# A change to a kernel

A Trainium2 kernel in Tile. Each change is traced through the code before it is run; then its result is given, and at the end why.

## The inputs

From the reference program:

~~~python
D_MODEL = 1024
BATCH = 1
SEQ = 512
DEPTH = 2
GRID_W = 64
CTX_LEN = 256
HEAD_DIM = 64
A_HEADS = 6
A_KV_HEADS = 2
WINDOW = 128
WIN_BLK = 128
B_HEADS = 4
B_QK_DIM = 32
C_HEADS = 6
NA_KH = 8
NA_KW = 16
Q_BLK = 128
N_MOD = 6
D_FF_RAW = -(-8 * D_MODEL // 3)
D_FF = -(-D_FF_RAW // 256) * 256
MIX_WIDTH = (A_HEADS + B_HEADS + C_HEADS) * HEAD_DIM
A_Q_W = A_HEADS * HEAD_DIM
A_KV_W = A_KV_HEADS * HEAD_DIM
B_QK_W = B_HEADS * 2 * B_QK_DIM
B_V_W = B_HEADS * HEAD_DIM
C_W = C_HEADS * HEAD_DIM
PROJ_WIDTH = A_Q_W + 2 * A_KV_W + 2 * B_QK_W + B_V_W + 3 * C_W
ROPE_BASE = 10000.0
LN_EPS = 1e-5
NEG_INF = -1e30
kernel_name = "hybrid_dit_parallel_head_groups"
_drawn_inputs = setup_inputs
def setup_inputs(seed: int = 0) -> dict:
    key = jax.random.key(seed)
    ks = jax.random.split(key, 24)
    f32 = jnp.float32
    beta = (8.0 * DEPTH) ** -0.25
    def nrm(k, shape, scale):
        return jax.random.normal(k, shape, f32) * scale
    return {
        "x": nrm(ks[0], (BATCH, SEQ, D_MODEL), 1.0),
        "c": nrm(ks[1], (BATCH, D_MODEL), 1.0),
        "ctx": nrm(ks[2], (BATCH, CTX_LEN, D_MODEL), 1.0),
        "c_ctx": nrm(ks[3], (D_MODEL,), 1.0),
        "w_ada": nrm(ks[4], (DEPTH, D_MODEL, N_MOD * D_MODEL), 0.5 * D_MODEL ** -0.5),
        "b_ada": nrm(ks[5], (DEPTH, N_MOD * D_MODEL), 0.02),
        "w_in": nrm(ks[6], (DEPTH, D_MODEL, PROJ_WIDTH), D_MODEL ** -0.5),
        "w_o": nrm(ks[7], (DEPTH, MIX_WIDTH, D_MODEL), beta * MIX_WIDTH ** -0.5),
        "sink": nrm(ks[8], (DEPTH, A_HEADS), 0.5),
        "lam_q1": nrm(ks[9], (DEPTH, B_QK_DIM), 0.1),
        "lam_k1": nrm(ks[10], (DEPTH, B_QK_DIM), 0.1),
        "lam_q2": nrm(ks[11], (DEPTH, B_QK_DIM), 0.1),
        "lam_k2": nrm(ks[12], (DEPTH, B_QK_DIM), 0.1),
        "subln_g": 1.0 + nrm(ks[13], (DEPTH, HEAD_DIM), 0.02),
        "na_bias": nrm(ks[14], (DEPTH, C_HEADS, 2 * NA_KH - 1, 2 * NA_KW - 1), 0.1),
        "ln1_g": 1.0 + nrm(ks[15], (DEPTH, D_MODEL), 0.02),
        "ln1_b": nrm(ks[16], (DEPTH, D_MODEL), 0.02),
        "w_ffn_in": nrm(ks[17], (DEPTH, D_MODEL, 2 * D_FF), D_MODEL ** -0.5),
        "w_ffn_out": nrm(ks[18], (DEPTH, D_FF, D_MODEL), beta * D_FF ** -0.5),
        "ln2_g": 1.0 + nrm(ks[19], (DEPTH, D_MODEL), 0.02),
        "ln2_b": nrm(ks[20], (DEPTH, D_MODEL), 0.02),
    }
def setup_inputs(seed=0):
    import zlib
    import numpy as np
    out = dict(_drawn_inputs(seed))
    spreads = {}
    factors = {'ctx': 3.431,
     'b_ada': 5.31,
     'sink': 64.0,
     'lam_q1': 8.0,
     'lam_k1': 8.0,
     'lam_q2': 8.0,
     'lam_k2': 8.0,
     'subln_g': 52.56,
     'na_bias': 64.0}
    for name, (base, spread) in spreads.items():
        noise = np.random.default_rng([zlib.crc32(name.encode()), seed]).standard_normal(out[name].shape)
        drawn = base * np.exp(spread * noise) if base else spread * noise
        out[name] = jnp.asarray(drawn.astype(out[name].dtype))
    for name, factor in factors.items():
        out[name] = (out[name] * factor).astype(out[name].dtype)
    return out
~~~

## The kernel

This version passes the check below. Parts that the changes do not touch are left out, as marked.

~~~python
import math
from contextlib import ExitStack
import numpy as np
import concourse.bass as bass
import concourse.tile as tile
from concourse import mybir
from concourse._compat import with_exitstack
F32 = mybir.dt.float32
F32R = mybir.dt.float32r
BF16 = mybir.dt.bfloat16
AF = mybir.ActivationFunctionType
ALU = mybir.AluOpType
AX = mybir.AxisListType
P = 128
D = 1024
KD = 8
SEQ = 512
CTX = 256
NT = SEQ + CTX
DEPTH = 2
DFF = 2816
KF = 22
NEG = -1e30
EPS = 1e-5
ALPHA = (2.0 * DEPTH) ** 0.25
QS = {"a": 0.125, "b": 32.0 ** -0.5, "c": 0.125}
PROJ = [("ak", 0), ("aq", 0), ("av", 0), ("aq", 1), ("aq", 2)]
# ... lines 28 to 31 left out
PROJ_COL = {"aq": 0, "ak": 384, "av": 512, "bq": 640, "bk": 896, "bv": 1152, "cq": 1408, "ck": 1792, "cv": 2176}
NPROJ = len(PROJ)
H0 = 0
G0 = 12288
VR, VSL = G0, 1536
QR, QSL = VR + 3 * VSL, 1536
KR, KSL = QR + 2 * QSL, 1536
# ... lines 39 to 41 left out
RTOT = W0 + 2 * WSL
SM = {}
# ... lines 44 to 47 left out
NSM = _c
def ffn_out_blocks(l):
    if l == 0:
        return [(f, k) for half in range(2) for f in range(KD) for k in range(11 * half, 11 * half + 11)]
    return [(f, k) for f in range(KD) for k in range(KF)]
@with_exitstack
def hybrid_dit_kernel(ctx: ExitStack, tc, xc, small, cbc, w_ada, w_in, w_o, w_fi, w_fo, cbias, rope, consts, out):
    nc = tc.nc
    cp = ctx.enter_context(tc.tile_pool(name="cp", bufs=1))
    pp = ctx.enter_context(tc.tile_pool(name="pp", bufs=3))
    tp = ctx.enter_context(tc.tile_pool(name="tp", bufs=4))
    rp = ctx.enter_context(tc.tile_pool(name="rp", bufs=3))
    st = ctx.enter_context(tc.tile_pool(name="st", bufs=16))
    dp = ctx.enter_context(tc.tile_pool(name="dp", bufs=1, space=bass.MemoryType.DRAM))
    ps = ctx.enter_context(tc.tile_pool(name="ps", bufs=1, space=bass.MemoryType.PSUM))
    R = cp.tile([P, RTOT], F32R, name="R")
    OZ = cp.tile([P, KD, NT], F32, name="OZ")
    RB = cp.tile([P, 2048], F32, name="RB")
    MK = cp.tile([P, 640], F32, name="MK")
    ident = cp.tile([P, P], F32, name="ident")
    bones = cp.tile([P, P], F32, name="bones")
    ones32 = cp.tile([P, 32], F32, name="ones32")
    mean_w = cp.tile([P, P], F32, name="mean_w")
    sm = cp.tile([P, NSM - 256], F32, name="sm")
    cs32 = cp.tile([P, KD, 32], F32, name="cs32")
    mod = [cp.tile([P, 2, 48], F32, name=f"mod{l}") for l in range(DEPTH)]
    ab = cp.tile([P, DEPTH, 2, 2, 2, KD], F32, name="ab")
    gp = cp.tile([P, DEPTH, 2, 2, KD], F32, name="gp")
    lam = cp.tile([P, DEPTH], F32, name="lam")
    nsink = cp.tile([P, 12], F32, name="nsink")
    gs = cp.tile([P, DEPTH], F32, name="gs")
    epsb = cp.tile([P, 1], F32, name="epsb")
    def G():
        return ps.tile([P, 512], F32, tag="g", name="g", bufs=2)
    def X():
        return ps.tile([P, 512], F32, tag="x", name="x", bufs=2)
    def SB():
        return ps.tile([P, 1024], F32, tag="s", name="s", bufs=2)
    x2d = dp.tile([KD, P, SEQ], F32, name="x2d")
    def T():
        return tp.tile([P, 512], F32, tag="t", name="t")
    def PT_(n=NT):
        return pp.tile([P, NT], F32, tag="P", name="P")[:, 0:n]
    def S1(n=1):
        return st.tile([P, 4], F32, tag="s", name="s")[:, 0:n]
    def smc(name, off=0, n=None):
        c, w = SM[name]
        return sm[:, c + off:c + off + (w - off if n is None else n)]
    def rows(base, stride):
        def f(k, part, c0, n):
            o = base + (2 * k + part) * stride + c0
            return R[:, o:o + n]
        return f
# ... lines 101 to 104 left out
    ADA_PROJ = {}
# ... lines 106 to 111 left out
    for n in range(NPROJ):
        chunks.append(("in", 0, n))
        chunks += [("ada", 0, c) for c in ADA_PROJ[n]]
    chunks += [("o", 0, f) for f in range(KD)]
    ada1 = 0
    for hf in range(2):
        for i in range(22 * hf, 22 * hf + 22):
            chunks.append(("fi", 0, i))
            if i >= 6 and ada1 < 48:
                chunks.append(("ada", 1, ada1))
                ada1 += 1
        for i in range(11 * hf, 11 * hf + 11):
            chunks.append(("fo", 0, i))
            if ada1 < 48 and hf == 0:
                chunks.append(("ada", 1, ada1))
                ada1 += 1
    assert ada1 == 48
    chunks += [("fo2", 0, i) for i in range(11, 22)]
    chunks += [("in", 1, i) for i in range(NPROJ)]
    chunks += [("o", 1, f) for f in range(KD)]
    chunks += [("fi", 1, i) for i in range(44)]
    chunks += [("fo", 1, i) for i in range(22)]
    src = {"ada": w_ada, "in": w_in, "o": w_o, "fi": w_fi, "fo": w_fo, "fo2": w_fo}
    pos = {c: i for i, c in enumerate(chunks)}
    wnext = {}
    _w = [c for c in chunks if c[0] != "ada"]
    for i, c in enumerate(_w[:-1]):
        wnext[c] = _w[i + 1]
    DEST = {("o", 0, 2): G0, ("o", 0, 3): EV0, ("o", 0, 4): QR, ("o", 0, 5): QR + 2048, ("o", 0, 6): QR + 4096,
            ("o", 0, 7): G0 + 2048,
            ("o", 1, 2): 8192, ("o", 1, 3): 10240, ("o", 1, 4): G0, ("o", 1, 5): QR, ("o", 1, 6): QR + 2048,
            ("o", 1, 7): QR + 4096,
            ("in", 1, 0): PT0, ("in", 1, 2): PT0 + 2048}
    for l in range(2):
        DEST.update({("fi", l, 2): PT0, ("fi", l, 3): PT0 + 2048, ("fi", l, 4): PT0 + 4096, ("fi", l, 5): EV0})
    for i in range(4):
        DEST[("fo", 1, 16 + i)] = 2048 * i
    RAW = 3
    raw = {}
    split = {}
    state = {"dma": 0, "slot": 0, "last": -1, "w": None}
    owner = {}
    def load_to(i):
        while state["dma"] < min(i, len(chunks)):
            j = state["dma"]
            kind, l, n = chunks[j]
            t = rp.tile([P, 1024], F32, tag="raw", name="raw")
            nc.sync.dma_start(out=t, in_=src[kind][l, n])
            raw[j] = t
            state["dma"] += 1
    def split_one(key):
        j = pos[key]
        kind, l, n = key
        load_to(j + 1)
        t = raw.pop(j)
        if key in DEST:
            o = DEST[key]
        else:
            o = W0 + (state["slot"] % 2) * WSL
            state["slot"] += 1
            owner[o] = key
        hi, lo = R[:, o:o + 1024], R[:, o + 1024:o + 2048]
        sc = 0.125 if kind == "in" and PROJ[n][0] in ("aq", "cq") else 1.0
        nc.scalar.activation(out=hi, in_=t, func=AF.Copy, scale=sc)
        nc.vector.scalar_tensor_tensor(out=lo, in0=t, scalar=sc, in1=hi.bitcast(F32), op0=ALU.mult, op1=ALU.subtract)
        split[key] = (o, hi, lo)
    def chunk(key, pre=True):
        j = pos[key]
        if j > state["last"]:
            state["last"] = j
        if key not in split:
            split_one(key)
        o, hi, lo = split[key]
        assert key in DEST or owner[o] == key, key
        if state["w"] != key:
            state["w"] = key
            if pre and key in wnext:
                presplit(wnext[key])
            load_to(state["last"] + 1 + RAW)
        return hi, lo
    def presplit(key):
        if key not in split and pos[key] < state["dma"] + 1 and pos[key] - state["last"] <= RAW:
            split_one(key)
    def raw_chunk(key):
        j = pos[key]
        assert j > state["last"], (key, chunks[state["last"]])
        state["last"] = j
        load_to(j + 1)
        t = raw.pop(j)
        load_to(j + RAW)
        return t
    def mm(outp, lhsT, rhs, start, stop):
        nc.tensor.matmul(out=outp, lhsT=lhsT, rhs=rhs, start=start, stop=stop)
    def gemm_step(wh, wl, kk, src_, k, c0, nn, outp, first, last):
        a, b = wh[:, kk * P:(kk + 1) * P], wl[:, kk * P:(kk + 1) * P]
        mh, ml = src_(k, 0, c0, nn), src_(k, 1, c0, nn)
        mm(outp, a, mh, first, False)
        mm(outp, a, ml, False, False)
        mm(outp, b, mh, False, last)
        return 3 * 0.2165 * nn / 512
    deferred = []
    def flush_deferred():
        while deferred:
            deferred.pop(0)()
    def weave(main, side, lead=0.0):
        tm, ts = 0.0, -lead
        side = iter(side)
        alive = True
        for q in main:
            tm += q
            while alive and ts <= tm:
                try:
                    ts += next(side)
                except StopIteration:
                    alive = False
        for _ in side:
            pass
    def drain(g):
        for _ in g:
            pass
    def ada_pe(c):
        t = raw_chunk(("ada", 0, c))
        b = G()
        for k in range(KD):
            g = k % 4
            nc.tensor.matmul(out=b[32 * g:32 * g + 32, 0:P], lhsT=cs32[:, k, :], rhs=t[:, k * P:(k + 1) * P],
                             start=(k < 4), stop=(k >= 4), tile_position=(0, 32 * g))
        a = T()[:, 0:P]
        nc.scalar.copy(out=a, in_=b[:, 0:P])
        def fin():
            nc.tensor.transpose(out=b[:, 0:P], in_=a, identity=ident)
            r = S1(2)
            nc.vector.tensor_reduce(out=r, in_=b[:, 0:P].rearrange("p (g m) -> p m g", g=4)[:, 0:2, :], axis=AX.X, op=ALU.add)
            nc.vector.tensor_scalar(out=mod[0][:, :, c], in0=r, scalar1=smc("b_ada", c, 1),
                                    scalar2=1.0 if c // 8 in (1, 4) else 0.0, op0=ALU.add, op1=ALU.add)
        return fin
    def ada_dve(c):
        t = raw_chunk(("ada", 1, c))
        for s in range(2 if c < 16 else 1):
            nc.vector.tensor_tensor_reduce(out=T().bitcast(BF16), in0=t, in1=RB[:, 1024 * s:1024 * s + 1024], scale=1.0,
                                           scalar=smc("b_ada", 48 + c, 1), op0=ALU.mult, op1=ALU.add,
                                           accum_out=mod[1][:, s, c:c + 1])
        if c in (15, 39):
            v = mod[1][:, :, c - 7:c + 1] if c == 15 else mod[1][:, 0, c - 7:c + 1]
            nc.vector.tensor_scalar(out=v, in0=v, scalar1=1.0, scalar2=None, op0=ALU.add)
    def modc(l, s, which, f):
        c = 8 * which + f
        return mod[l][:, s, c:c + 1]
    def lnp(l, which):
        return smc("ln", l * 32 + which * 8, 8)
    def make_ab(l, ln, s, ml, scx, shx):
        g, b = lnp(l, 2 * ln), lnp(l, 2 * ln + 1)
        sc = mod[ml][:, s, 8 * scx:8 * scx + 8]
        sh = mod[ml][:, s, 8 * shx:8 * shx + 8]
        nc.vector.tensor_tensor(out=ab[:, l, ln, s, 0, :], in0=g, in1=sc, op=ALU.mult)
        t = st.tile([P, 8], F32, tag="s8", name="s8", bufs=2)
        nc.vector.tensor_tensor(out=t, in0=b, in1=sc, op=ALU.mult)
        nc.vector.tensor_tensor(out=ab[:, l, ln, s, 1, :], in0=t, in1=sh, op=ALU.add)
    def make_gate(l, w):
        ns = 2 if l == 0 else 1
        c = 16 if w == 0 else 40
        nc.vector.tensor_scalar(out=gp[:, l, w, 0:ns, :], in0=mod[l][:, 0:ns, c:c + 8], scalar1=1.0 / ALPHA, scalar2=None, op0=ALU.mult)
    class Sums:
        t = None
        def get(self):
            if self.t is None:
                self.t = SB()
            return self.t
    def resid(l, w, f, s, c0, n, acc, sb):
        z = OZ[:, f, c0:c0 + n]
        nc.vector.scalar_tensor_tensor(out=z, in0=acc, scalar=gp[:, l, w, s, f:f + 1], in1=z, op0=ALU.mult, op1=ALU.add)
        q = T()[:, 0:n]
        nc.scalar.activation(out=q, in_=z, func=AF.Square)
        def sums():
            j = f % 4
            for o, v in ((0, z), (512, q)):
                nc.tensor.matmul(out=sb.get()[32 * j:32 * j + 32, o:o + n], lhsT=ones32, rhs=v,
                                 start=(f < 4), stop=(f >= 4), tile_position=(0, 32 * j))
        deferred.append(sums)
    def ln(l, w, s, c0, n, sb, last=False):
        hd = h_sq if (l == 1 and w == 0) else h_nt
        su, sq = sb.get()[:, 0:n], sb.get()[:, 512:512 + n]
        t1, t2 = T()[:, 0:n], T()[:, 0:n]
        nc.scalar.copy(out=t1, in_=su)
        nc.scalar.copy(out=t2, in_=sq)
        yield 1.2 * n / 512
        mm(su, mean_w, t1, True, True)
        mm(sq, mean_w, t2, True, True)
        m2 = T()[:, 0:n]
        nc.scalar.activation(out=m2, in_=su, func=AF.Square)
        nc.vector.tensor_tensor(out=m2, in0=sq, in1=m2, op=ALU.subtract)
        nc.vector.tensor_scalar(out=m2, in0=m2, scalar1=0.0, scalar2=EPS / ALPHA ** 2, op0=ALU.max, op1=ALU.add)
        nc.scalar.activation(out=m2, in_=m2, func=AF.Sqrt)
        rs, mr = PT_(n), PT_(n)
        nc.vector.reciprocal(out=rs, in_=m2)
        nc.vector.tensor_tensor(out=mr, in0=su, in1=rs, op=ALU.mult)
        yield 3.5 * n / 512
        for f in range(KD):
            z = OZ[:, f, c0:c0 + n]
            nc.vector.tensor_tensor(out=z, in0=z, in1=rs, op=ALU.mult)
            nc.vector.tensor_tensor(out=z, in0=z, in1=mr, op=ALU.subtract)
            if last:
                o = T()[:, 0:n]
                nc.scalar.activation(out=o, in_=z, func=AF.Identity, scale=lnp(l, 2)[:, f:f + 1], bias=lnp(l, 3)[:, f:f + 1])
                nc.sync.dma_start(out=out[f, :, c0:c0 + n], in_=o)
                yield 1.4 * n / 512
                continue
            A, B = ab[:, l, w, s, 0, f:f + 1], ab[:, l, w, s, 1, f:f + 1]
            hi, lo = hd(f, 0, c0, n), hd(f, 1, c0, n)
            t = T()[:, 0:n]
            nc.vector.tensor_scalar(out=t, in0=z, scalar1=A, scalar2=B, op0=ALU.mult, op1=ALU.add)
            nc.scalar.copy(out=hi, in_=t)
            nc.vector.tensor_tensor(out=lo, in0=t, in1=hi.bitcast(F32), op=ALU.subtract)
            if w == 0 or s == 0:
                nc.gpsimd.tensor_scalar(out=z, in0=z, scalar1=lnp(l, 2 * w)[:, f:f + 1], scalar2=lnp(l, 2 * w + 1)[:, f:f + 1],
                                        op0=ALU.mult, op1=ALU.add)
                if w == 1:
                    nc.sync.dma_start(out=x2d[f], in_=z)
            yield 2.3 * n / 512
    scr = {}
    done = set()
    def perm_q(a):
        return a.rearrange("p (r j c) -> p j r c", r=8, j=4)
    def out_q(a):
        return a.rearrange("p (j r c) -> p j r c", j=4, r=8)
    def c_order(o, i):
        i4 = i.rearrange("p (r c) -> p r c", c=64)[:, :, 8:56].rearrange("p r (t c) -> p t r c", c=16)
        ie = i.rearrange("p (r e c) -> p r e c", r=8, c=8)[:, :, 0:8:7, :]
        return ((o[:, 0:384].rearrange("p (t r c) -> p t r c", r=8, c=16), i4),
                (o[:, 384:512].rearrange("p (r e c) -> p r e c", r=8, c=8), ie))
    ev_i = [0]
    def ev_slot():
        o = EV0 + (ev_i[0] % 2) * EVSL
        ev_i[0] += 1
        return o
    vslot = {}
    v_i = [0]
    vuse = {}
    def proj(l, n, only=None, pre=True):
        kind, i = PROJ[n]
        grp, typ = kind
        key = (l, kind, i)
        wh, wl = chunk(("in", l, n), pre)
        streams = [(0, 0, SEQ)]
        if l == 0 or typ != "q":
            streams.append((1, SEQ, CTX))
        if only is not None:
            streams = [q for q in streams if q[0] in only]
        if typ == "v":
            if key not in vslot:
                vs = VR + (v_i[0] % 3) * VSL
                v_i[0] += 1
                while vuse.get(vs, 0) > 0:
                    yield None
                vuse[vs] = (6 if grp == "a" else 2) * (2 if l == 0 else 1)
                vslot[key] = vs
            vs = vslot[key]
        elif key not in scr:
            scr[key] = dp.tile([P, 2, NT], F32R, name=f"scr_{l}_{kind}_{i}")
        final = streams[-1][0] == 1 or (l == 1 and typ == "q")
        for s, c0, nn in streams:
            acc = G()[:, 0:nn]
            for k in range(KD):
                yield gemm_step(wh, wl, k, h_nt, k, c0, nn, acc, k == 0, k == KD - 1)
                if k == 3:
                    flush_deferred()
            if typ == "v":
                t = T()
                if s == 0 and grp == "c":
                    for dv, sv in c_order(t, acc):
                        nc.scalar.copy(out=dv, in_=sv)
                else:
                    nc.scalar.copy(out=t[:, 0:nn], in_=acc)
                def vfin(t=t, s=s, nn=nn, vs=vs, key=key):
                    b2 = G()
                    nk = nn // P
                    for q in range(nk):
                        nc.tensor.transpose(out=b2[:, q * P:(q + 1) * P], in_=t[:, q * P:(q + 1) * P], identity=ident)
                    k0 = 0 if s == 0 else 4
                    V = R[:, vs:vs + VSL].rearrange("p (k h t d) -> p k h t d", k=6, h=2, t=2)
                    iv = b2[:, 0:nn].rearrange("p (k h d) -> p k h d", h=2, d=64)
                    nc.scalar.copy(out=V[:, k0:k0 + nk, :, 0, :], in_=iv)
                    nc.vector.tensor_tensor(out=V[:, k0:k0 + nk, :, 1, :], in0=iv,
                                            in1=V[:, k0:k0 + nk, :, 0, :].bitcast(F32), op=ALU.subtract)
                    if s == 1:
                        done.add(key)
                deferred.append(vfin)
                continue
            eo = ev_slot()
            hi, lo = R[:, eo:eo + nn], R[:, eo + nn:eo + 2 * nn]
            sc = QS["b"] if kind == "bq" else 1.0
            if s == 0 and grp in "ab":
                o = 0 if grp == "a" else 1024
                cos, sin = RB[:, o:o + 512], RB[:, o + 512:o + 1024]
                sw = T()
                q = T()
                m = [(a + 16) % 32 if grp == "a" else a ^ 8 for a in range(32)]
                nc.vector.stream_shuffle(out=sw, in_=acc, mask=m)
                nc.vector.tensor_tensor(out=q, in0=acc, in1=cos, op=ALU.mult)
                nc.gpsimd.tensor_tensor(out=sw, in0=sw, in1=sin, op=ALU.mult)
                nc.vector.tensor_tensor(out=q, in0=q, in1=sw, op=ALU.add)
                nc.scalar.activation(out=hi, in_=q, func=AF.Copy, scale=sc)
                nc.vector.scalar_tensor_tensor(out=lo, in0=q, scalar=sc, in1=hi.bitcast(F32), op0=ALU.mult, op1=ALU.subtract)
            elif s == 0 and typ == "q":
                nc.scalar.copy(out=out_q(hi), in_=perm_q(acc))
                nc.vector.tensor_tensor(out=out_q(lo), in0=perm_q(acc), in1=out_q(hi).bitcast(F32), op=ALU.subtract)
            elif s == 0:
                for (hv, sv), (lv, _) in zip(c_order(hi, acc), c_order(lo, acc)):
                    nc.scalar.copy(out=hv, in_=sv)
                    nc.vector.tensor_tensor(out=lv, in0=sv, in1=hv.bitcast(F32), op=ALU.subtract)
            else:
                nc.scalar.activation(out=hi, in_=acc, func=AF.Copy, scale=sc)
                nc.vector.scalar_tensor_tensor(out=lo, in0=acc, scalar=sc, in1=hi.bitcast(F32), op0=ALU.mult, op1=ALU.subtract)
            nc.sync.dma_start(out=scr[key][:, :, c0:c0 + nn].bitcast(F32),
                              in_=R[:, eo:eo + 2 * nn].rearrange("p (t n) -> p t n", t=2).bitcast(F32))
        if typ != "v" and final:
            done.add(key)
        if n == 10:
            nc.vector.memset(RB[:, 1792:2048], 0.0)
    q_i, k_i = [0], [0]
    qs, ks = {}, {}
    cb_i = [0]
    cbs = {}
    def heads(l):
        out_ = []
        for h in range(6):
            out_.append(("a", h))
        for h in range(4):
            out_.append(("b", h))
        for h in range(6):
            out_.append(("c", h))
        return out_
    def needs(l, grp, h):
        if grp == "a":
            return [(l, "ak", 0), (l, "aq", h // 2)]
        return [(l, grp + "k", h // 2), (l, grp + "q", h // 2)]
    def load_head(l, grp, h):
        nq = NT if l == 0 else SEQ
        qsl = QR + (q_i[0] % 2) * QSL
        q_i[0] += 1
# ... lines 452 to 454 left out
        if grp == "b":
# ... lines 456 to 459 left out
            Q = R[:, qsl:qsl + 2 * NT].rearrange("p (m n) -> p m n", m=2)
            K = R[:, ksl:ksl + 2 * NT].rearrange("p (m n) -> p m n", m=2)
# ... lines 462 to 471 left out
        if grp == "c" or h % 3 == 0:
            ksl = KR + (k_i[0] % 2) * KSL
            k_i[0] += 1
            K = R[:, ksl:ksl + 2 * NT].rearrange("p (m n) -> p m n", m=2)
# ... lines 476 to 484 left out
    def load_bias(l, h):
        o = (cb_i[0] % 2) * 768
        cb_i[0] += 1
        cbs[(l, h)] = o
        nc.sync.dma_start(out=RB[:, o:o + 768], in_=cbias[l, h])
    class Unit:
        pass
    def attn(l):
# ... lines 493 to 505 left out
        def load_upto(i, force):
            while loaded[0] <= min(i, len(hl) - 1):
                g, h = hl[loaded[0]]
                ok = all(x in done for x in needs(l, g, h))
                if not ok:
                    return False
                load_head(l, g, h)
                loaded[0] += 1
            return True
        def scores(u):
            PF = u.S = SB()
# ... lines 517 to 533 left out
            K = [R[:, ksl + e * NT:ksl + (e + 1) * NT] for e in range(2)]
# ... lines 535 to 540 left out
            if g == "a":
                w = list(range(max(b - 1, 0), min(b + 1, 3) + 1))
                W = P * len(w)
# ... lines 544 to 565 left out
        def rowmax(u):
            u.P = PT_()
            u.sum = S1()
            u.nm = S1()
            sv = u.S[:, u.sp:u.sp + u.n]
            if u.grp == "b":
                nc.vector.tensor_reduce(out=u.nm, in_=sv, axis=AX.X, op=ALU.max, negate=True)
                return
            ov = u.P[:, 0:u.n]
            if isinstance(u.mask, tuple):
                t, o, sd = u.mask
                half = u.n // 2
                mv = t[:, o:o + half].rearrange("p (t n) -> p t n", t=1)
                mv = bass.AP(tensor=mv.tensor, offset=mv.offset, ap=[list(mv.ap[0]), [sd, 2], [1, half]])
                sv = sv.rearrange("p (t n) -> p t n", t=2)
                ov = ov.rearrange("p (t n) -> p t n", t=2)
            else:
                mv = u.mask
            init = 3.0e38
            u.ne = u.n
            if u.grp == "a":
                init = nsink[:, l * 6 + u.h:l * 6 + u.h + 1]
                nc.gpsimd.tensor_copy(out=u.P[:, u.n:u.n + 1], in_=init)
                u.ne = u.n + 1
            nc.vector.tensor_tensor_reduce(out=ov, in0=sv, in1=mv, scale=-1.0, scalar=init, op0=ALU.add, op1=ALU.min,
                                           accum_out=u.nm)
        def expo(u):
            if u.grp == "b":
                nc.scalar.activation(out=u.P[:, 0:u.n], in_=u.S[:, u.sp:u.sp + u.n], func=AF.Exp, bias=u.nm, accum_out=u.sum)
            else:
                pv = u.P[:, 0:u.ne]
                nc.scalar.activation(out=pv, in_=pv, func=AF.Exp, scale=-1.0, bias=u.nm, accum_out=u.sum)
        def norm(u, prev):
            r = S1()
            nc.vector.reciprocal(out=r, in_=u.sum)
            pv = u.P[:, 0:u.n]
            if u.grp != "b":
                nc.vector.tensor_scalar(out=pv, in0=pv, scalar1=r, scalar2=None, op0=ALU.mult)
                return
            if u.m == 0:
                u.r = r
                return
            c1 = S1()
            nc.vector.tensor_tensor(out=c1, in0=r, in1=lam[:, l:l + 1], op=ALU.mult)
            nc.vector.tensor_scalar(out=pv, in0=pv, scalar1=c1, scalar2=None, op0=ALU.mult)
            nc.vector.scalar_tensor_tensor(out=pv, in0=prev.P[:, 0:u.n], scalar=prev.r, in1=pv, op0=ALU.mult, op1=ALU.subtract)
        PT = R[:, PT0:PT0 + 6144].rearrange("p (t k q) -> p t k q", t=2, k=6)
        def transp(u):
            k = u.kts
            if len(k) == 4 and k[1] - k[0] == 1:
                grps = [(0, 4, None)]
            elif len(k) == 2:
                grps = [(0, 2, 1)]
            elif len(k) == 6:
                grps = [(0, 3, 1), (3, 3, 1)]
            else:
                nw = len(k) - 2
                grps = [(0, nw, k[1] - k[0]), (nw, 2, 1)]
            qc = slice(u.b * P, (u.b + 1) * P)
            los = []
            bk = None
            for i0, n, sd in grps:
                if bk is None or len(k) > 4:
                    bk, off = X(), 0
                iv = bk[:, off:off + n * P]
                for i in range(n):
                    nc.tensor.transpose(out=iv[:, i * P:(i + 1) * P], in_=u.P[:, (i0 + i) * P:(i0 + i + 1) * P], identity=ident)
                off += n * P
                ovs = []
                for t in range(2):
                    if sd is None:
                        base = PT[:, t, k[i0]:k[i0] + 1, qc]
                        ov = bass.AP(tensor=base.tensor, offset=base.offset,
                                     ap=[list(base.ap[0]), [(k[2] - k[0]) * 512, 2], [512, 2], [1, P]])
                    else:
                        ov = PT[:, t, k[i0]:k[i0] + sd * (n - 1) + 1:sd, qc]
                    ovs.append(ov)
                if sd is None:
                    iv = iv.rearrange("p (a k q) -> p a k q", a=2, k=2)
                else:
                    iv = iv.rearrange("p (k q) -> p k q", q=P)
                nc.scalar.copy(out=ovs[0], in_=iv)
                los.append((ovs[1], iv, ovs[0]))
            return los
        def transp_lo(los):
            for o, iv, h in los:
                nc.vector.tensor_tensor(out=o, in0=iv, in1=h.bitcast(F32), op=ALU.subtract)
        def av(u):
            g, h = u.grp, u.h
            if g == "a":
                vs, hh = vslot[(l, "av", 0)], h // 3
                ot = h // 2
            elif g == "b":
                vs, hh = vslot[(l, "bv", h // 2)], h % 2
                ot = 3 + h // 2
            else:
                vs, hh = vslot[(l, "cv", h // 2)], h % 2
                ot = 5 + h // 2
            vuse[vs] -= 1
            V = R[:, vs:vs + VSL].rearrange("p (k h d) -> p k h d", k=6, h=2)
            ab_ = X()
            pieces = []
            if u.s == 1:
                nq = 256
                for i in range(2):
                    pieces.append((4 + i, PT[:, :, i, 0:256], ab_[:, 0:256]))
            else:
                nq = 512
                for kt in (4,):
                    pieces.append((kt, PT[:, :, kt, :], ab_[:, :]))
                for kt in range(4):
                    if g == "a":
                        q0, q1 = max(kt - 1, 0) * P, (min(kt + 1, 3) + 1) * P
                        pieces.append((kt, PT[:, :, kt, q0:q1], ab_[:, q0:q1]))
                    elif g == "b":
                        pieces.append((kt, PT[:, :, kt, :], ab_[:, :]))
                    elif kt < 3:
                        pieces.append((kt, PT[:, :, kt, kt * P:(kt + 2) * P], ab_[:, kt * P:(kt + 2) * P]))
                    else:
                        pieces.append((kt, PT[:, :, kt, :].rearrange("p t (b q) -> p t b q", q=P)[:, :, 0:4:3, :],
                                       ab_[:, :].rearrange("p (b q) -> p b q", q=P)[:, 0:4:3, :]))
            if u.s == 0:
                pieces.append((5, PT[:, :, 5, :], ab_[:, :]))
            for i, (kt, pv, ov) in enumerate(pieces):
                for t in range(2):
                    mm(ov, V[:, kt, hh, :], pv[:, t], i == 0 and t == 0, i == len(pieces) - 1 and t == 1)
            a = 64 * (h % 2)
            t = T()
            nc.scalar.copy(out=t[0:64, 0:nq], in_=ab_[64:128, 0:nq])
            o = OZ[a:a + 64, ot, (0 if u.s == 0 else SEQ):(SEQ if u.s == 0 else NT)]
            i0, i1 = ab_[0:64, 0:nq], t[0:64, 0:nq]
            if g == "c" and u.s == 0:
                o, i0, i1 = perm_q(o), out_q(i0), out_q(i1)
            nc.vector.tensor_tensor(out=o, in0=i0, in1=i1, op=ALU.add)
            ocount[(l, ot)] = ocount.get((l, ot), 0) + 1
            if ocount[(l, ot)] == (4 if l == 0 else 2):
                if ot == 4:
                    b_norm()
                    odone[(l, 3)] = odone[(l, 4)] = True
                elif ot != 3:
                    odone[(l, ot)] = True
        def b_norm():
            for k in (3, 4):
                for c0, n in ((0, SEQ),) + (((SEQ, CTX),) if l == 0 else ()):
                    q = T()[:, 0:n]
                    bb = X()[:, 0:n]
                    z = OZ[:, k, c0:c0 + n]
                    nc.scalar.activation(out=q, in_=z, func=AF.Square)
                    nc.tensor.matmul(out=bb, lhsT=bones, rhs=q, start=True, stop=True)
                    nc.scalar.activation(out=q, in_=bb, func=AF.Sqrt, scale=1.0 / 64, bias=epsb)
                    nc.vector.reciprocal(out=q, in_=q)
                    nc.vector.tensor_tensor(out=z, in0=z, in1=q, op=ALU.mult)
        N = len(units)
        def get(i):
            return units[i] if 0 <= i < N else None
        def prep(u):
            hi_ = hidx[(u.grp, u.h)]
            if u.first:
                while not load_upto(hi_, True):
                    yield "need"
            else:
                load_upto(hi_ + 1, False)
            scores(u)
        yield from prep(units[0])
        for ti in range(N + 3):
            u, u1, u2, u3, nx = get(ti), get(ti - 1), get(ti - 2), get(ti - 3), get(ti + 1)
            if u is not None:
                rowmax(u)
                expo(u)
            yield "fill"
            if nx is not None:
                yield from prep(nx)
            else:
                att["s_done"] = u is None
            if u3 is not None and u3.lastb:
                g, h = u3.grp, u3.h
                vk = (l, g + "v", 0 if g == "a" else h // 2)
                while vk not in done:
                    yield "need"
                av(u3)
            los = []
            if u2 is not None and not (u2.grp == "b" and u2.m == 0):
                los = transp(u2)
            transp_lo(los)
            if u1 is not None:
                norm(u1, u2)
            yield "fill"
    def n_fills(l):
        return 2 * ((6 if l == 0 else 4) * (6 + 8 + 6) + 3)
    def conv_o(l, k):
        for c0, n in ((0, SEQ),) + (((SEQ, CTX),) if l == 0 else ()):
            z = OZ[:, k, c0:c0 + n]
            hi, lo = o_l[l](k, 0, c0, n), o_l[l](k, 1, c0, n)
            b = k in (3, 4)
            sc = gs[:, l:l + 1] if b else 1.0
            nc.scalar.activation(out=hi, in_=z, func=AF.Identity if b else AF.Copy, scale=sc)
            nc.vector.scalar_tensor_tensor(out=lo, in0=z, scalar=sc, in1=hi.bitcast(F32), op0=ALU.mult, op1=ALU.subtract)
        if l == 0:
            nc.sync.dma_start(out=OZ[:, k, :], in_=xc[k])
        else:
            nc.sync.dma_start(out=OZ[:, k, 0:SEQ], in_=x2d[k])
    def wo_first(l, s, c0, nn, sb):
        make_gate(l, 0)
        conv = 0
        act = []
        nf = 0
        while nf < KD or act:
            while conv < KD and odone.get((l, conv)):
                conv_o(l, conv)
                conv += 1
            while len(act) < 2 and nf < KD:
                wh, wl = chunk(("o", l, nf), nf < KD - 1)
                act.append([nf, 0, G()[:, 0:nn], wh, wl])
                nf += 1
            a = next((q for q in act if q[1] < conv), None)
            if a is None:
                yield None
                continue
            f, k, acc, wh, wl = a
            yield gemm_step(wh, wl, k, o_l[l], k, c0, nn, acc, k == 0, k == KD - 1)
            if k == 3:
                flush_deferred()
            a[1] += 1
            if a[1] == KD:
                act.remove(a)
                resid(l, 0, f, s, c0, nn, acc, sb)
        flush_deferred()
    def wo_second(l, s, c0, nn, sb):
        for f in range(KD):
            wh, wl = chunk(("o", l, f), False)
            acc = G()[:, 0:nn]
            for k in range(KD):
                yield gemm_step(wh, wl, k, o_l[l], k, c0, nn, acc, k == 0, k == KD - 1)
                if k == 3:
                    flush_deferred()
            resid(l, 0, f, s, c0, nn, acc, sb)
            if f < 2:
                split_one(("fi", l, f))
        flush_deferred()
    def pair(l, pr, q, streams, ada=None, pre=(True, True)):
        hs = h_nt if l == 0 else h_sq
        g = g_l[l]
        ts = {}
        for gu in range(2):
            key = ("fi", l, 2 * pr + gu)
            wh, wl = chunk(key, pre[gu])
            both = SB() if len(streams) == 2 else G()
            for i, (s, c0, nn) in enumerate(streams):
                acc = both[:, 512 * i:512 * i + nn]
                for k in range(KD):
                    yield gemm_step(wh, wl, k, hs, k, c0, nn, acc, k == 0, k == KD - 1)
                    if k == 3:
                        flush_deferred()
                if gu == 0:
                    t = T()[:, 0:nn]
                    ts[c0] = t
                    nc.scalar.activation(out=t, in_=acc, func=AF.Silu)
                else:
                    t = ts[c0]
                    nc.vector.tensor_tensor(out=t, in0=t, in1=acc, op=ALU.mult)
                    hi, lo = g(q, 0, c0, nn), g(q, 1, c0, nn)
                    nc.scalar.copy(out=hi, in_=t)
                    nc.vector.tensor_tensor(out=lo, in0=t, in1=hi.bitcast(F32), op=ALU.subtract)
            if ada is not None:
                ada()
    def ffn_out(l, kind, base, fs, k0, per, streams, res, ada=None):
        g = g_l[l]
        prev = None
        for f in fs:
            both = SB() if len(streams) == 2 else G()
            bs = [(c0, nn, both[:, 512 * i:512 * i + nn]) for i, (c0, nn) in enumerate(streams)]
            for k in range(per):
                ci, bo = divmod(base + f * per + k, 8)
                if kind is None:
                    wh, wl = chunk(("fo", l, ci), False)
                else:
                    wh, wl = chunk((kind, l, ci), (kind, ci) != ("fo2", 21))
                if ada is not None and ci != prev:
                    prev = ci
                    ada()
                for c0, nn, b in bs:
                    yield gemm_step(wh, wl, bo, g, k0 + k, c0, nn, b, k == 0, k == per - 1)
                if k == 4:
                    flush_deferred()
            for s, c0, nn, sb in res:
                acc = next(b[:, c0 - m0:c0 - m0 + nn] for m0, mn, b in bs if m0 <= c0 < m0 + mn)
                if sb is not None:
                    resid(l, 1, f, s, c0, nn, acc, sb)
                else:
                    z = OZ[:, f, c0:c0 + nn]
                    nc.vector.scalar_tensor_tensor(out=z, in0=acc, scalar=gp[:, l, 1, s, f:f + 1], in1=z,
                                                   op0=ALU.mult, op1=ALU.add)
        if res[0][3] is not None:
            flush_deferred()
    att = {"s_done": False}
    odone = {}
    ocount = {}
# ... lines 863 to 900 left out
    with ExitStack():
# ... lines 902 to 908 left out
        nc.vector.memset(mean_w, 1.0 / 32768)
        nc.vector.memset(epsb, EPS)
        nc.vector.memset(bones, 0.0)
        nc.vector.memset(bones[0:64, 0:64], 1.0)
        nc.vector.memset(bones[64:128, 64:128], 1.0)
        nc.scalar.activation(out=cs32[:, :, 0:2], in_=smc("cT").rearrange("p (k s) -> p k s", s=2), func=AF.Silu)
        nc.vector.tensor_scalar(out=nsink, in0=smc("sink"), scalar1=-1.0, scalar2=None, op0=ALU.mult)
        for l in range(DEPTH):
            lam_init = 0.8 - 0.6 * math.exp(-0.3 * l)
            e = []
            for q in range(2):
                d = S1()
                tt = lamv[:, 256 + 32 * (2 * l + q):288 + 32 * (2 * l + q)]
                o = l * 128 + q * 64
                nc.vector.tensor_tensor_reduce(out=tt, in0=lamv[:, o:o + 32], in1=lamv[:, o + 32:o + 64], scale=1.0, scalar=0.0,
                                               op0=ALU.mult, op1=ALU.add, accum_out=d)
                x = S1()
                nc.scalar.activation(out=x, in_=d, func=AF.Exp)
                e.append(x)
            nc.vector.tensor_tensor(out=lam[:, l:l + 1], in0=e[0], in1=e[1], op=ALU.subtract)
            nc.vector.tensor_scalar(out=lam[:, l:l + 1], in0=lam[:, l:l + 1], scalar1=lam_init, scalar2=None, op0=ALU.add)
            nc.vector.tensor_scalar(out=gs[:, l:l + 1], in0=smc("subg", l, 1), scalar1=1.0 - lam_init, scalar2=None, op0=ALU.mult)
        L0 = [(0, 0, SEQ), (1, SEQ, CTX)]
        for k in range(KD):
            f1 = ada_pe(k)
            f2 = ada_pe(8 + k)
            x = PT_()
            nc.sync.dma_start(out=x, in_=xc[k])
            f1()
            f2()
            for s, c0, nn in L0:
                A, B = modc(0, s, 1, k), modc(0, s, 0, k)
                hi, lo = h_nt(k, 0, c0, nn), h_nt(k, 1, c0, nn)
                t = T()[:, 0:nn]
                nc.vector.tensor_scalar(out=t, in0=x[:, c0:c0 + nn], scalar1=A, scalar2=B, op0=ALU.mult, op1=ALU.add)
                nc.scalar.copy(out=hi, in_=t)
                nc.vector.tensor_tensor(out=lo, in0=t, in1=hi.bitcast(F32), op=ALU.subtract)
# ... lines 946 to 948 left out
        def main0():
            for n in range(NPROJ):
                yield from proj(0, n)
                for c in ADA_PROJ[n]:
                    deferred.append(ada_pe(c))
                    yield 0.75
            flush_deferred()
            yield from wo_first(0, 0, 0, SEQ, sa)
        total = NPROJ * 36 * 0.2165 + 32 * 0.75 + 8.0
        run_attention(0, main0(), total, 20.0)
        nc.sync.dma_start(out=RB, in_=cbc)
        nc.scalar.activation(out=RB, in_=RB, func=AF.Silu)
        for s in range(2):
            make_ab(0, 0, s, 0, 4, 3)
        make_gate(0, 1)
        weave(wo_second(0, 1, SEQ, CTX, sb_), ln(0, 0, 0, 0, SEQ, sa))
        def lag_pairs(l, a, b, sums):
            def first():
                for pr in range(3):
                    yield from pair(l, pr, pr, [a], pre=(True, pr < 2))
            weave(first(), ln(l, 0, b[0], b[1], b[2], sums))
            for pr in range(3):
                drain(pair(l, pr, pr, [b], pre=(False, False)))
        ada_n = [0]
        def ada_next():
            if ada_n[0] < 48:
                ada_dve(ada_n[0])
                ada_n[0] += 1
# ... lines 977 to 989 left out
        def first1():
            for n in range(4):
                yield from proj(1, n, (0,))
        weave(first1(), ln(0, 1, 1, SEQ, CTX, sb_))
        sa, sb_ = Sums(), Sums()
        def main1():
            yield from proj(1, 0, (1,), False)
            yield from proj(1, 2, (1,), False)
            for n in range(4, NPROJ):
                yield from proj(1, n)
            flush_deferred()
            yield from wo_first(1, 0, 0, 256, sa)
# ... lines 1002 to 1040 left out
    tiles = []
# ... lines 1042 to 1059 left out
def _blocks(w, order):
    K, F = w.shape
    b = w.reshape(K // P, P, F // P, P).transpose(2, 0, 1, 3)
    fs = np.array([o[0] for o in order])
    ks = np.array([o[1] for o in order])
    b = b[fs, ks]
    return np.ascontiguousarray(b.reshape(len(order) // 8, 8, P, P).transpose(0, 2, 1, 3)).reshape(len(order) // 8, P, 1024)
def kernel(**inputs):
# ... lines 1068 to 1084 left out
    def put(name, v):
        c, w = SM[name]
        small[:, c:c + w] = v.reshape(v.shape[0], w) if v.shape[0] == P else np.broadcast_to(v.reshape(1, w), (P, w))
# ... lines 1088 to 1100 left out
    for name, v in ins:
        v = np.ascontiguousarray(v)
        arrays[f"in_{name}_dram"] = v
        args.append(nc.dram_tensor(f"in_{name}_dram", v.shape, mybir.dt.from_np(v.dtype), kind="ExternalInput").ap())
    args.append(nc.dram_tensor("out_0_dram", (KD, P, SEQ), F32, kind="ExternalOutput").ap())
# ... lines 1106 to 1111 left out
~~~

## The check

Each version is built for the chip and then run in the instruction-level simulator with its race detector on. The run must end, and the outputs must be finite and agree with the reference within bounds. A version can fail by a data race, a semaphore race, a deadlock, NaN or inf, wrong values, a read of memory that it has not written, or a refusal by the build. The simulator fills memory that was never written with NaN and refuses most reads of bytes that still belong to an earlier tile. Tile gives a tile its slot at its first write; tiles of one tag take their slots in the order in which the code first writes them, while other ready work may be reordered; a deadlock over slots is found when the kernel is built. The race detector takes semaphore waits and drains, with what follows from them, as order. Queue order serves between TensorE's matmuls and transposes, except in the row-tile case below; on another engine it does not order a compute instruction's write after an earlier compute instruction's read, whatever the distance. It also counts as data races, when nothing orders them, two engines on one PSUM bank and 32-partition quadrant, reads included; two matmuls from different row tiles of one tiling mode into one bank and quadrant; and two Pool instructions in which different Q7 cores both read or both write the same 16 partitions, the cores being counted from each operand's start partition. A wait on an engine's compute instruction covers its earlier compute instructions. Most reads of SBUF or PSUM bytes last written under another tensor's name are refused, padding included.

## Change 1, to the kernel above

~~~diff
--- before.py
+++ after.py
@@ -254,6 +254,12 @@
         if c in (15, 39):
             v = mod[1][:, :, c - 7:c + 1] if c == 15 else mod[1][:, 0, c - 7:c + 1]
             nc.vector.tensor_scalar(out=v, in0=v, scalar1=1.0, scalar2=None, op0=ALU.add)
+    def rsqrt(o, v, t):
+        nc.scalar.activation(out=o, in_=v, func=AF.Sqrt)
+        nc.vector.reciprocal(out=o, in_=o)
+        nc.vector.scalar_tensor_tensor(out=t, in0=v, scalar=-0.5, in1=o, op0=ALU.mult, op1=ALU.mult)
+        nc.vector.tensor_tensor(out=t, in0=t, in1=o, op=ALU.mult)
+        nc.vector.scalar_tensor_tensor(out=o, in0=t, scalar=1.5, in1=o, op0=ALU.add, op1=ALU.mult)
     def modc(l, s, which, f):
         c = 8 * which + f
         return mod[l][:, s, c:c + 1]
@@ -301,9 +307,8 @@
         nc.scalar.activation(out=m2, in_=su, func=AF.Square)
         nc.vector.tensor_tensor(out=m2, in0=sq, in1=m2, op=ALU.subtract)
         nc.vector.tensor_scalar(out=m2, in0=m2, scalar1=0.0, scalar2=EPS / ALPHA ** 2, op0=ALU.max, op1=ALU.add)
-        nc.scalar.activation(out=m2, in_=m2, func=AF.Sqrt)
         rs, mr = PT_(n), PT_(n)
-        nc.vector.reciprocal(out=rs, in_=m2)
+        rsqrt(rs, m2, mr)
         nc.vector.tensor_tensor(out=mr, in0=su, in1=rs, op=ALU.mult)
         yield 3.5 * n / 512
         for f in range(KD):
@@ -712,9 +717,10 @@
                     z = OZ[:, k, c0:c0 + n]
                     nc.scalar.activation(out=q, in_=z, func=AF.Square)
                     nc.tensor.matmul(out=bb, lhsT=bones, rhs=q, start=True, stop=True)
-                    nc.scalar.activation(out=q, in_=bb, func=AF.Sqrt, scale=1.0 / 64, bias=epsb)
-                    nc.vector.reciprocal(out=q, in_=q)
-                    nc.vector.tensor_tensor(out=z, in0=z, in1=q, op=ALU.mult)
+                    nc.scalar.activation(out=q, in_=bb, func=AF.Identity, scale=1.0 / 64, bias=epsb)
+                    rs, t = T()[:, 0:n], T()[:, 0:n]
+                    rsqrt(rs, q, t)
+                    nc.vector.tensor_tensor(out=z, in0=z, in1=rs, op=ALU.mult)
         N = len(units)
         def get(i):
             return units[i] if 0 <= i < N else None
~~~

### Trace

1. The hunks in order.
 - Hunk 1 adds the helper `rsqrt(o, v, t)`: one ScalarE Sqrt and four VectorE instructions over caller buffers. It allocates nothing.
 - Hunk 2, in `ln`, drops the in-place Sqrt on `m2` and the reciprocal into `rs`, and calls `rsqrt(rs, m2, mr)`. It touches `m2` (tag "t", 4 slots) and `rs`, `mr` (tag "P", 3 slots).
 - Hunk 3, in `b_norm`, turns the Sqrt out of PSUM into an Identity into `q`, adds two tiles `rs`, `t` of tag "t", and multiplies `z` by `rs`. It touches `bb` (tag "x") and `OZ`.

2. Arithmetic of the helper. With v the variance, `o` becomes y = 1/sqrt(v). Then `t` = (v · -0.5) · y, next `t` = -0.5·v·y², and finally `o` = (t + 1.5) · y. That is the Newton step y(1.5 − 0.5·v·y²) for the inverse root. At v = 4 and y = 0.5: t = -1, then -0.5, and o = 1.0·0.5 = 0.5, the fixed point. The Sqrt table has a loose error budget by the Trainium skill (the ScalarE activation LUT page), and the step squares that relative error, so the result is nearer the true value than before.

3. Range. In `ln`, `op0=ALU.max, op1=ALU.add` leaves `m2` at or above EPS/ALPHA² = 1e-5/2 = 5e-6, so y is at most about 447 and v·y² is about 1. In `b_norm`, `q` = bb/64 + 1e-5, and bb is a sum of squares, so y is at most about 316. Nothing overflows, and no zero reaches the reciprocal.

4. Does the Identity give the Sqrt's old argument? The old call took Sqrt(scale·bb + bias); the new one writes scale·bb + bias with the same `scale=1.0 / 64, bias=epsb`, and `rsqrt` takes the root. ACTIVATE computes func(scale·in + bias), so the mean square plus eps lands in `q`. `epsb` is written by `nc.vector.memset(epsb, EPS)` at setup.

5. Operand legality. Every new VectorE operand is fp32 in SBUF from partition 0 over 128 partitions and n columns; the two-input instructions therefore start in one quadrant. PSUM is read only by the Identity on ScalarE, as the removed Sqrt read it. The last helper instruction has `out=o, in1=o` on exactly the same elements, and `scalar_tensor_tensor` has two tensor inputs, so no split of one tensor over both read ports arises. The reciprocal in place is over identical elements too. No bf16 output or accumulator is involved.

6. First writes in `ln`. Is `mr` read before it is written? The Sqrt writes `rs[:, 0:n]`. The first `scalar_tensor_tensor` writes all of `mr[:, 0:n]` from `m2` and `rs`, and only then is `t` read. After the helper, `tensor_tensor(out=mr, in0=su, in1=rs)` overwrites `mr` in full. The write after the helper's read of `mr` is a dependency on a tracked tile, and Tile generates its wait; no access here is outside Tile's tracking.

7. Slots in `ln`. `rs` is still first written before `mr`, so the order on tag "P" is unchanged and both still live through the loop over f. `m2` lives three VectorE instructions longer, with no `T()` and no yield between. The pair side holds one `t` tile in the `lag_pairs` weave; `t1` and `t2` end at the two mean matmuls, so `m2` plus that one leave two of four slots free when the helper runs. No new wait on a slot appears.

8. Slots in `b_norm`. Formerly one `t` tile lived per trip; now `q`, `rs` and `t` live together, three of four slots. There are four trips at layer 0 (k = 3, 4 by two streams) and two at layer 1. Can tiles held by the other generator make this a deadlock? `av` ends with its own `t` before `b_norm`: its copy and the final add both precede in code. What remains is what sits in `deferred`: a `vfin` with its `t`, and `ada_pe` closures each with an `a` tile.

9. Take as a bound for the worst case at layer 0 that after a v projection's second stream `deferred` holds [vfin, fin, fin], three tiles, when the attention side runs `b_norm`. Then `q` takes the last slot and `rs` waits. The readers of the held `a` tiles are `nc.tensor.transpose(out=b[:, 0:P], in_=a, identity=ident)`. They need `a`, `ident` and their own `b`, all written earlier in code, and take no new slot. They are ready work and may run ahead of the blocked `rs`, so both `a` tiles come free. That gives slots for `rs` and `t`.

10. The `vfin` tile is harder: its transposes need `b2 = G()`, which follows the next projection's `acc` on tag "g". If `b2` had to wait on something behind `b_norm`, would three slots still be there? Only one `vfin` can be pending, because `flush_deferred()` runs at k == 3 of every stream's gemm before the next `vfin` is appended. One held slot and three for `b_norm` make four, exactly enough without `vfin` moving.

11. The split case: `vfin` and one `a` pending, `b_norm` traced, then a second `ada_pe` after it. The order on "t" is vfin's t, a1, q, rs, t, ..., a2. `q` and `rs` take the two free slots, and `t` needs one back; a1's transpose supplies it as in step 9. a2 comes later on the tag and `b_norm` does not depend on it. After trip 1, `q`, `rs` and `t` have all ended by the multiply into `z`, and trips 2 to 4 reuse the slots. No cycle.

12. Could rope tiles `sw`, `q` or `resid` tiles be held as well? The rope pair is read in the same code stretch without a yield. `resid` in `wo_first` is reached only when an accumulator has all eight k, which needs conv = 8 and so `odone` for 3 and 4, set after `b_norm()`. `main0` also flushes before `wo_first`. At layer 1 only one `vfin` can be held, for the projections there defer no `ada_pe`. The pump lines are left out; the bound does not rest on them.

13. PSUM and `q`. `bb` is read by the Identity instead of the Sqrt, on the same engine, and is released at the same point. `q` is overwritten after the matmul reads it, as the removed Sqrt did; the wait follows from the data through `bb` and from Tile's tracking of `q`. The removed instructions carried no explicit waits.

14. Names. `rsqrt` is defined in the kernel body before either caller runs, `b_norm`'s `rs` and `t` are its own locals, and `T` is still the outer function. Both new tiles have tag "t" and the shape [P, 512], cut to n, so SBUF does not grow.

15. Weighing: no fault was found. The riskiest new access is the third "t" tile in `b_norm`, against tiles held by `deferred`. It closes on the transpose `in_=a` being ready without a new slot, and on `flush_deferred()` at k == 3 limiting the pending `vfin` to one. Values should move slightly toward the reference. The forecast is a pass, with a small remaining risk of a slot deadlock at build.

Verdict before the run: it passes the check (chance of passing: 90 in 100).

### Result

The version passed the check.

## Why change 1 passed

A near version deadlocked:

~~~text
DeadlockException: Deadlock detected!
Tile P_3854 (needed by I-3856, InstActivation from kernel.py::721) is waiting for a slot of tag 'P' (without tag= or offset=, a tile's tag is its name) of pool 'pp' (bufs=3); all of that tag's slots are held by P_3753, P_3797, P_3829.
Tile x_3877 (needed by I-3879, InstMatmult from kernel.py::719) is waiting for a slot of tag 'x' (without tag= or offset=, a tile's tag is its name) of pool 'ps' (bufs=2); all of that tag's slots are held by x_3851, x_3864.
[cut]
~~~

From that version to this one:

~~~diff
--- before.py
+++ after.py
@@ -718,8 +718,8 @@
                     nc.scalar.activation(out=q, in_=z, func=AF.Square)
                     nc.tensor.matmul(out=bb, lhsT=bones, rhs=q, start=True, stop=True)
-                    v, t = PT_(n), PT_(n)
-                    nc.scalar.activation(out=v, in_=bb, func=AF.Identity, scale=1.0 / 64, bias=epsb)
-                    rsqrt(q, v, t)
-                    nc.vector.tensor_tensor(out=z, in0=z, in1=q, op=ALU.mult)
+                    nc.scalar.activation(out=q, in_=bb, func=AF.Identity, scale=1.0 / 64, bias=epsb)
+                    rs, t = T()[:, 0:n], T()[:, 0:n]
+                    rsqrt(rs, q, t)
+                    nc.vector.tensor_tensor(out=z, in0=z, in1=rs, op=ALU.mult)
         N = len(units)
         def get(i):
~~~

The risky spot is `b_norm`, called inside `av(u3)`. There `rowmax(u)` has already taken a "P" tile, while u1 and u2 still hold theirs: `transp(u2)` and `norm(u1, u2)` are traced after `av(u3)`. All three "P" slots are therefore in use. This version holds because `rs, t = T()[:, 0:n], T()[:, 0:n]` asks only for tag "t", and `out=q, in_=bb` lets the Identity free `bb` without any new slot.

The near version wrote the Identity into `v` from `PT_(n)`. Its message fits: `P_3854`, needed by I-3856, an InstActivation, waits while P_3753, P_3797 and P_3829 (likely those of u2, u1 and u) hold the tag. Freeing u2's tile needs its transposes, which write `X()` tiles later in code than every `bb`. `x_3877`, the matmul's tile (likely the third `bb`), waits on x_3851 and x_3864, likely the first two, which cannot be released until the Identity runs. Since tiles of one tag are first written in code order, u2's transposes cannot overtake, and the cycle closes.

With "t", the tiles that may still be held in `deferred` are read by instructions that need neither a "P" nor an "x" slot.

On a chip. No chip run of this version is shown, and a pass in the simulator leaves that open.

The trace in hindsight. The forecast was right. Steps 8 to 11 decided it by counting "t" slots in `b_norm`: `q`, `rs` and `t` make three of four, and one pending `vfin` fills the fourth. Step 13 adds that `bb` is released at the same point, the other half of the protection. Step 7 is false where it says "`m2` lives three VectorE instructions longer": its last reader was the reciprocal and is now the first `scalar_tensor_tensor`, one VectorE instruction later. Its conclusion stands. Step 9's "three tiles" rests on the left-out `ADA_PROJ`, so that number is a guess. The pass settles the doubt over a slot deadlock at build and over values within the check's bounds.

To carry over. When scratch tiles are added in code called from the middle of a software pipeline, list who holds each slot of the chosen tag at that point. Check that the instruction freeing a PSUM tile does not wait on a slot whose holders can only be freed through later tiles of that PSUM tag.
